# A change to a kernel

A Trainium2 kernel in Tile. Each change is traced through the code before it is run; then its result is given, and at the end why.

## The inputs

From the reference program:

~~~python
D_MODEL = 2048
BATCH = 1
SEQ = 256
DEPTH = 2
HEAD_DIM = 128
ROPE_THETA = 10000.0
BLOCK_Q = 128
EPS = 1e-6
NEG_INF = -1e30
A_HEADS = 8
A_KV_HEADS = 2
IDX_HEADS = 16
IDX_DIM = 128
IDX_TOPK = 256
CONV_CH = 1024
CONV_WIDTH = 31
C_HEADS = 8
N_BRANCH = 3
A_WIDTH = A_HEADS * HEAD_DIM
A_KV_WIDTH = A_KV_HEADS * HEAD_DIM
C_WIDTH = C_HEADS * HEAD_DIM
SPLITS = (A_WIDTH, A_KV_WIDTH, A_KV_WIDTH, A_WIDTH,
          IDX_HEADS * IDX_DIM, IDX_DIM, IDX_HEADS,
          2 * CONV_CH, CONV_CH,
          C_WIDTH, C_WIDTH, C_WIDTH, C_WIDTH,
          N_BRANCH * D_MODEL)
IN_WIDTH = sum(SPLITS)
kernel_name = "hybrid_dsa_conformer_stickbreak_block"
_drawn_inputs = setup_inputs
def setup_inputs(seed: int = 0) -> dict:
    key = jax.random.key(seed)
    ks = jax.random.split(key, 14)
    f32 = jnp.float32
    nrm = lambda k, shape, scale: jax.random.normal(k, shape, f32) * scale
    return {
        "x": nrm(ks[0], (BATCH, SEQ, D_MODEL), 1.0),
        "norm_w": 1.0 + nrm(ks[1], (DEPTH, D_MODEL), 0.02),
        "w_in": nrm(ks[2], (DEPTH, D_MODEL, IN_WIDTH), D_MODEL ** -0.5),
        "conv_w": nrm(ks[3], (DEPTH, CONV_WIDTH, 1, CONV_CH), CONV_WIDTH ** -0.5),
        "conv_b": nrm(ks[4], (DEPTH, CONV_CH), 0.01),
        "conv_ln_w": 1.0 + nrm(ks[5], (DEPTH, CONV_CH), 0.02),
        "conv_ln_b": nrm(ks[6], (DEPTH, CONV_CH), 0.01),
        "w_a_out": nrm(ks[7], (DEPTH, A_WIDTH, D_MODEL), A_WIDTH ** -0.5),
        "w_b_out": nrm(ks[8], (DEPTH, CONV_CH, D_MODEL), CONV_CH ** -0.5),
        "w_c_out": nrm(ks[9], (DEPTH, C_WIDTH, D_MODEL), C_WIDTH ** -0.5),
        "w_out": nrm(ks[10], (DEPTH, D_MODEL, D_MODEL), (2.0 * D_MODEL) ** -0.5),
        "final_norm_w": 1.0 + nrm(ks[11], (D_MODEL,), 0.02),
    }
def setup_inputs(seed=0):
    import zlib
    import numpy as np
    out = dict(_drawn_inputs(seed))
    spreads = {}
    factors = {'norm_w': 4.499, 'conv_b': 8.0, 'conv_ln_w': 8.0, 'conv_ln_b': 8.0, 'final_norm_w': 2.91}
    for name, (base, spread) in spreads.items():
        noise = np.random.default_rng([zlib.crc32(name.encode()), seed]).standard_normal(out[name].shape)
        drawn = base * np.exp(spread * noise) if base else spread * noise
        out[name] = __import__('jax').numpy.asarray(drawn.astype(out[name].dtype))
    for name, factor in factors.items():
        out[name] = (out[name] * factor).astype(out[name].dtype)
    return out
~~~

## The kernel

This version passes the check below. Parts that the changes do not touch are left out, as marked.

~~~python
from contextlib import ExitStack, nullcontext
from functools import partial
import concourse.bass as bass
import concourse.tile as tile
from concourse import mybir
from concourse._compat import with_exitstack
F32 = mybir.dt.float32
F32R = mybir.dt.float32r
U16 = mybir.dt.uint16
AF = mybir.ActivationFunctionType
ALU = mybir.AluOpType
AX = mybir.AxisListType
P = 128
S = 256
NT = S // P
D = 2048
KD = D // P
CW = 1024
KC = CW // P
DEPTH = 2
NH = 8
NIH = 16
TOPK = 64
TAPS = 31
PRE = 2
URGENT = 10 ** 6
EPS = 1e-6
NEG = -1e30
TAKEN = -3e38
RATES = (1.2, 1.1, 2.1)
LEAD = 4
TURN = (8, 8)
EARLY = (4, 6)
LATE = (6, 6)
MERGED = ((3, 7), (3, 6), (3, 5))
FAST = ((0, 0), (0, 1))
SCALE = float(128 ** -0.5)
WI_SCALE = float(16 ** -0.5 * 128 ** -0.5)
O_QA, O_KA, O_VA, O_ZA = 0, 1024, 1280, 1536
O_QI, O_KI, O_WI = 2560, 4608, 4736
O_UA, O_UG, O_ZB = 4752, 5776, 6800
O_QC, O_KC, O_VC, O_ZC, O_G = 7824, 8848, 9872, 10896, 11920
P_CW, P_CB, P_LW, P_LB, P_END = 0, 248, 256, 264, 272
C_NW, C_X, C_ID, C_ONE, C_CB, C_SM, C_UP, C_MEAN, C_COS, C_SIN, C_PR = (
    0, 32, 544, 672, 800, 1056, 1184, 1312, 1440, 1696, 1952)
C_END = C_PR + DEPTH * P_END
@with_exitstack
def trunk(ctx: ExitStack, tc: tile.TileContext, x, xt, w_in, w_a, w_b, w_c, w_out,
          fnw, consts, out):
    nc = tc.nc
    cp = ctx.enter_context(tc.tile_pool(name="consts", bufs=1))
    wp = ctx.enter_context(tc.tile_pool(name="weights", bufs=1))
    sp = ctx.enter_context(tc.tile_pool(name="slots", bufs=1))
    tp = ctx.enter_context(tc.tile_pool(name="temps", bufs=1))
    dp = ctx.enter_context(tc.tile_pool(name="scratch", bufs=1, space=bass.MemoryType.DRAM))
    ap = ctx.enter_context(tc.tile_pool(name="acc", bufs=2, space=bass.MemoryType.PSUM))
    mp = ctx.enter_context(tc.tile_pool(name="mm", bufs=2, space=bass.MemoryType.PSUM))
    cst = cp.tile([P, C_END], F32, name="cst")
    xin = x.rearrange("(t p) d -> p t d", p=P)
    first = [None]
    def queued():
        return tc.issue_after(first[0].ins) if first[0] is not None else nullcontext()
    idle = tp.tile([P, P], F32, tag="dg", bufs=1, name="idle")
    nc.vector.memset(idle, 0.0)
    eps = cp.tile([P, 1], F32, name="eps")
# ... lines 66 to 70 left out
    upper_r, ones_r = (cp.tile([P, P], F32R, name=n) for n in ("upper_r", "ones_r"))
    def heads(a, n):
        return a.unsqueeze(1).to_broadcast([a.shape[0], n, a.shape[-1]])
# ... lines 74 to 76 left out
    uid = [0]
    def nm(s):
        uid[0] += 1
        return f"{s}_{uid[0]}"
    def slot(dt=F32):
        return sp.tile([P, KC, S], dt, tag="s8", bufs=12, name=nm("s8"))
    def big():
        return [slot(), slot()]
    def at(b, k):
        return b[k // KC][:, k % KC, :]
    def parts(n, own=()):
        own = list(own)
        return own + [slot(F32R).rearrange("p (k w) t -> p k w t", w=2) for _ in range(n // 4 - len(own))]
    def part(b, i, k, n=1, ts=slice(0, S)):
        return b[k // 4][:, k % 4:k % 4 + n, i, ts]
    def hi(b, k, n=1, ts=slice(0, S)):
        return part(b, 0, k, n, ts)
    def lo(b, k, n=1, ts=slice(0, S)):
        return part(b, 1, k, n, ts)
    def split_at(b, k, n, src, ts=slice(0, S)):
        split(hi(b, k, n, ts), lo(b, k, n, ts), src)
    def mm_tile():
        return mp.tile([P, 1024], F32, tag="mm", name=nm("mm"))
    def acc_tile():
        return ap.tile([P, 2, 512], F32, tag="acc", name=nm("acc"))
    def t4(dt=F32):
        return tp.tile([P, 1024], dt, tag="t4", bufs=8, name=nm("t4"))
    def ev():
        return tp.tile([P, 512], F32, tag="ev", bufs=3, name=nm("ev"))
    def small(w=16, bufs=8):
        return tp.tile([P, w], F32, tag=f"sm{w}", bufs=bufs, name=nm("sm"))
    waiting = []
    count = [0]
    stages = []
    def advance(e):
        try:
            e[1] = count[0] + next(e[0])
        except StopIteration:
            (stages if e in stages else turns).remove(e)
    turns = []
    def background(mm):
        for e in turns + stages[:2]:
            if e[1] <= count[0]:
                with tc.issue_after(mm.ins):
                    advance(e)
                break
    def settle():
        while turns:
            advance(turns[0])
    def words(slots):
        if slots:
            both = sp.tile([P, 4096], U16, tag="s8", bufs=12, name=nm("s8"))
            return both[:, :2048], both[:, 2048:]
        return tuple(tp.tile([P, 2048], U16, tag="t4", bufs=8, name=nm("t4")) for _ in range(2))
    def turn_in(src, dst, then=None, slots=True, turn=TURN, early=False):
        own, cols = words(slots)
        rows = own.rearrange("p (t w d) -> p t w d", t=NT, w=2)
        s16 = src.bitcast(U16).rearrange("p t (d w) -> p t d w", w=2)
        with tc.high_priority():
            for i in range(2):
                nc.scalar.copy(rows[:, :, i, :], s16[:, :, :, i])
        def steps():
            yield turn[0]
            with tc.high_priority() if turn in MERGED else nullcontext():
                for t in range(NT):
                    nc.sync.dma_start(cols.rearrange("p (g t) -> p g t", g=8)[:, :, t * P:(t + 1) * P],
                                      own[:, t * 1024:(t + 1) * 1024], transpose=True)
            yield turn[1]
            halves_ = cols.rearrange("p (w f t) -> p w f t", w=2, f=4)
            into = own.bitcast(F32).rearrange("p (f t) -> p f t", f=4) if dst is None else dst
            d16 = into.bitcast(U16).rearrange("p f (t w) -> p f t w", w=2)
            bound = turn == LATE or turn in MERGED
            with tc.issue_after(lows[0].ins) if bound else nullcontext(), tc.high_priority() if bound else nullcontext():
                nc.vector.tensor_copy(d16[:, :, :, 1], halves_[:, 1])
            with tc.issue_after(highs[0].ins) if bound else nullcontext(), tc.high_priority() if bound else nullcontext():
                (nc.vector.tensor_copy if early else nc.scalar.copy)(d16[:, :, :, 0], halves_[:, 0])
            if dst is None:
                then(into, cols.bitcast(F32).rearrange("p (f t) -> p f t", f=4))
            elif then is not None:
                then()
        turns.append([steps(), count[0] + 0])
        advance(turns[-1])
    def start(gen):
        stages.append([gen, 0])
    def finish():
        while stages:
            advance(stages[0])
    hold = [False]
    def drain(after):
        if hold[0]:
            return
        while waiting and waiting[0][0] <= 0:
            with tc.issue_after(after.ins):
                for f in waiting.pop(0)[1]:
                    f()
            break
        for it in waiting:
            it[0] -= 1
    def flush():
        while waiting:
            for f in waiting.pop(0)[1]:
                f()
# ... lines 179 to 181 left out
    highs = [None]
    def paced(dst, src):
        mark, copy = small(3, 12), small(5, 4)
        with tc.high_priority():
            nc.scalar.copy(mark, landed[0][:, 0, 0:3])
        seen = nc.gpsimd.tensor_copy(copy[:, :3], mark)
        with tc.issue_after(seen.ins):
            nc.gpsimd.dma_start(dst, src)
    def operands(shape):
        return tuple(wp.tile(shape, F32R, tag=t, bufs=3, name=nm(t)) for t in ("wh", "wl"))
    def load_unit(w, k0, kn, segs, dst=None):
        n = sum(c for _, c in segs)
        raw = wp.tile([P, kn, n], F32, tag="raw", bufs=6, name=nm("raw"))
# ... lines 195 to 214 left out
    def high(u):
        with tc.high_priority():
            highs[0] = nc.scalar.copy(u[1], u[0])
        landed[0] = u[1].bitcast(F32)
    def low(u):
        with tc.high_priority():
            sub = nc.vector.tensor_sub(u[2], u[0], u[1].bitcast(F32))
        lows[0] = sub
        drain(sub)
    def unit(*args, **kw):
        u = load_unit(*args, **kw)
        high(u)
        low(u)
        return u[1:]
    def mult(o, lhsT, rhs, start, stop):
        newest[0] = nc.tensor.matmul(o, lhsT, rhs, start=start, stop=stop, skip_group_check=True)
        return newest[0]
    def chunk_T(w, c0, n, act, nk, t0=0):
        acc = acc_tile()
        nf = n // P
        nt = S - t0
        ku = min(8, 1024 // n)
        for k0 in range(0, nk, ku):
            wh, wl = unit(w, k0, ku, [(c0, n)])
            for k in range(ku):
                both = act[(k0 + k) // 4][:, (k0 + k) % 4, :, t0:]
                for f in range(nf):
                    mult(acc[:, f, :2 * nt].rearrange("p (w t) -> p w t", w=2), wh[:, k, f * P:(f + 1) * P],
                         both, k0 + k == 0, False)
            for k in range(ku):
                for f in range(nf):
                    mm = mult(acc[:, f, :nt], wl[:, k, f * P:(f + 1) * P], hi(act, k0 + k)[:, 0, t0:],
                              False, k0 + k == nk - 1)
            background(mm)
        return acc[:, :nf, :2 * nt]
    def total(acc, dst):
        with tc.high_priority():
            nt = acc.shape[2] // 2
            nc.scalar.copy(dst, acc[:, :, nt:])
            nc.vector.tensor_add(dst, acc[:, :, :nt], dst)
    def summed(acc):
        nf = acc.shape[1]
        v = ev()[:, :nf * acc.shape[2] // 2]
        v3 = v.rearrange("p (f t) -> p f t", f=nf)
        total(acc, v3)
        return v, v3
    def chunk_first(act, units):
        acc = acc_tile()
        for k0 in range(0, KD, 2):
            ks, between = units(k0)
            order = [(n, u) for n in range(3) for u in ks]
            if between:
                order = [(n, u) for u in ks for n in range(2)] + [(2, u) for u in ks]
            for m, (n, (k, w_)) in enumerate(order):
                if m == len(ks) and between:
                    between()
                i, j = ((0, 0), (1, 0), (0, 1))[n]
                for t in range(NT):
                    mm = mult(acc[:, t, :], part(act, i, k)[:, 0, t * P:(t + 1) * P], w_[j],
                              k == 0 and n == 0, k == KD - 1 and n == 2)
            background(mm)
        return acc
    def token_products(accs, n, w_, act, k0, ku, nk, ts):
        for i, j in ((0, 0), (1, 0), (0, 1)):
            for t, acc in zip(ts, accs):
                for k in range(ku):
                    a = part(act, i, k0 + k, 1, slice(t * P, (t + 1) * P))[:, 0, :]
                    mm = mult(acc[:, :n], a, w_[j][:, k, :], k0 + k == 0 and i == 0 and j == 0,
                              k0 + k == nk - 1 and j == 1)
        return mm
    def chunk_steps(w, segs, act, nk, ku=2, whole=False):
        acc = acc_tile()
        n = sum(c for _, c in segs)
        accs = [acc[:, t, :] for t in range(NT)]
        for k0 in range(0, nk, ku):
            background(token_products(accs, n, unit(w, k0, ku, segs), act, k0, ku, nk, range(NT)))
            yield
        return acc if whole else accs
    def chunk_W(w, c0, act):
        acc = acc_tile()
        for k0 in range(0, KD, 2):
            background(token_products([acc[:, t, :] for t in range(NT)], 512, unit(w, k0, 2, [(c0, 512)]), act, k0, 2, KD,
                                      range(NT)))
        return acc
    def chunk_N(*args, **kw):
        steps = chunk_steps(*args, **kw)
        while True:
            try:
                next(steps)
            except StopIteration as e:
                return e.value
    def rsqrt_mean(ssum, n, buf=None):
        w_ = ssum.shape[-1]
        if buf is None:
            buf = small(8)[:, :4 * w_]
        if not isinstance(buf, tuple):
            buf = tuple(buf[:, i * w_:(i + 1) * w_] for i in range(4))
        r, m, a, b = buf
        with tc.high_priority(offset=URGENT):
            nc.scalar.activation(r, ssum, AF.Sqrt, scale=1.0 / n, bias=eps)
            nc.vector.tensor_scalar(m, ssum, 1.0 / n, EPS, op0=ALU.mult, op1=ALU.add)
            nc.vector.reciprocal(r, r)
            nc.vector.tensor_mul(a, r, r)
            nc.vector.scalar_tensor_tensor(b, m, -0.5, a, op0=ALU.mult, op1=ALU.mult)
            nc.vector.scalar_tensor_tensor(r, b, 1.5, r, op0=ALU.add, op1=ALU.mult)
        return r
    def warm_sqrt():
        d = small(1, 2)
        tc.keep_in_program_order(nc.scalar.activation(d, eps, AF.Sqrt))
    def diag_cols(r):
        dg = tp.tile([P, S], F32, tag="dg", bufs=1, name=nm("dg"))
        with tc.high_priority(offset=URGENT):
            for t in range(NT):
                nc.vector.tensor_scalar(dg[:, t * P:(t + 1) * P], ident, r[:, t:t + 1], None, op0=ALU.mult)
        return dg
    def split(h, l, src):
        nc.scalar.copy(h, src)
        nc.vector.tensor_sub(l, src, h.bitcast(F32))
    def pair(n):
        return tuple(tp.tile([P, n], F32R, tag=t, bufs=2, name=nm(t)) for t in ("ph", "pl"))
    def rope(acc, dst):
        a, a3 = summed(acc)
        nh, nt = a3.shape[1:]
        sw = ev()[:, :nh * nt]
        with tc.high_priority():
            nc.scalar.copy(sw[0:64, :], a[64:128, :])
            nc.scalar.copy(sw[64:128, :], a[0:64, :])
            s3 = sw.rearrange("p (h t) -> p h t", h=nh)
            nc.vector.tensor_mul(dst, a3, cos2[:, :nh, S - nt:])
            nc.vector.tensor_mul(s3, s3, sin2[:, :nh, S - nt:])
            nc.vector.tensor_add(dst, dst, s3)
    def sigmoid_of(a):
        sg = ev()
        with tc.high_priority():
            nc.scalar.activation(sg, a, AF.Sigmoid)
        return sg.rearrange("p (h t) -> p h t", h=2)
    def gate(c0, o, b, w, hx, park=None, slots=True, turn=TURN):
        def gated(k, z, v):
            nc.scalar.activation(v, z, AF.Sigmoid)
            nc.vector.tensor_mul(z, v, z)
            nc.vector.tensor_mul(z, z, o[:, k:k + 4, :])
            b.extend(parts(4))
            split_at(b, k, 4, z)
            if park is not None:
                for i in range(k, k + 4, 2):
                    nc.gpsimd.dma_start(park[:, i:i + 2], part(b, slice(0, 2), i, 2))
        for k in range(0, KC, 4):
            turn_in(chunk_W(w, c0 + k * P, hx), None, partial(gated, k), slots, turn)
    def taps(yT, cv, pr, c0, q):
        d = TAPS - 1 - q
        last = d == 0
        o = cv[:, c0:c0 + 4, :] if last else t4().rearrange("p (c t) -> p c t", c=4)
        for i in range(4):
            c = c0 + i
            wq = pr[:, P_CW + c * TAPS + q:P_CW + c * TAPS + q + 1]
            if last:
                nc.scalar.activation(o[:, i, :], yT[:, c, :], AF.Identity, scale=wq,
                                     bias=pr[:, P_CB + c:P_CB + c + 1])
            else:
                nc.scalar.activation(o[:, i, :S - d], yT[:, c, :S - d], AF.Copy, scale=wq)
        if not last:
            to = cv[:, c0:c0 + 4, d:]
            nc.vector.tensor_add(to, to, o[:, :, :S - d])
    def x_squares(xc, ssq, q, ts, offset=URGENT):
        n = xc[0].shape[-1]
        sq = ev()
        with tc.high_priority(offset=offset):
            for xt, t in zip(xc, ts):
                nc.scalar.activation(sq[:, :n], xt, AF.Square, accum_out=ssq[:, t, q:q + 1])
    def x_turn(xc, ps=None, k0=0, k1=4):
        if ps is None:
            ps = mm_tile().rearrange("p (k t) -> p k t", t=S)
        for kk in range(k0, k1):
            for i in range(NT):
                nc.tensor.transpose(ps[:, kk, i * P:(i + 1) * P], xc[:, i, kk * P:(kk + 1) * P], ident)
        return ps
    def x_parts(ps, xn, k, nw, n):
        xT, ux = xn
        xs = xT[k // KC][:, k % KC:k % KC + n, :]
        nc.vector.tensor_mul(xs, ps, nw[:, k:k + n].unsqueeze(2).to_broadcast([P, n, S]))
        split_at(ux, k, n, xs)
    def ssq_total(ssq):
        s = small(2)[:, :ssq.shape[1]]
        with tc.high_priority(offset=URGENT):
            nc.vector.reduce_sum(s, ssq, axis=AX.X)
        return s
    x1 = dp.tile([NT, P, D], F32, name="x1")
    parked = [dp.tile([P, KC, 2, S], F32R, name=f"parked{b}") for b in range(3)]
    gates = [dp.tile([NT, P, D], F32, name=f"gates{b}") for b in range(3)]
    xn = (big(), parts(KD))
    def load_x(k):
        with tc.high_priority(offset=URGENT), queued():
            dma = nc.sync.dma_start(xn[0][k // KC][:, k % KC:k % KC + 2, :], xt[:, k:k + 2, :])
        first[0] = dma
    with tc.high_priority(offset=URGENT):
        for c0, c1 in ((0, C_X + S), (C_X + S, C_ID)):
            nc.scalar.dma_start(cst[:, c0:c1], consts[:, c0:c1])
    warm_sqrt()
    ssq = None
    tail = None
    for layer in range(DEPTH):
        w = w_in[layer]
        nw = cst[:, C_NW + layer * KD:C_NW + (layer + 1) * KD]
        pr = cst[:, C_PR + layer * P_END:C_PR + (layer + 1) * P_END]
        hx = parts(KD)
        xT, ux = xn
        rb = tp.tile([P, S], F32, tag="rb", bufs=1, name=nm("rb"))
        seg = [[(O_UG, 512)], [(O_UA, 512)]]
        with tc.manual_schedule(engines={nc.vector.engine}), ExitStack() as order:
            def x_pair(k, xT=xT, layer=layer):
                if layer == 0 and k == 0:
                    return cst[:, C_X:C_ID].rearrange("p (k t) -> p k t", k=2)
                return xT[k // KC][:, k % KC:k % KC + 2, :]
            def scale_x(i):
                k = i * 2
                xs = x_pair(k)
                if layer:
                    nc.vector.tensor_mul(xs, xs, heads(rb, 2))
                else:
                    for j in range(2):
                        nc.vector.scalar_tensor_tensor(xs[:, j, :], xs[:, j, :], nw[:, k + j:k + j + 1], rb,
                                                       op0=ALU.mult, op1=ALU.mult)
                nc.scalar.copy(hi(hx, k, 2), xs)
            def low_x(i):
                k = i * 2
                xs = x_pair(k)
                nc.vector.tensor_sub(lo(hx, k, 2), xs, hi(hx, k, 2).bitcast(F32))
            def spread(v):
                rps = mm_tile()
                with tc.high_priority(offset=URGENT), tc.issue_after(newest[0].ins):
                    nc.tensor.matmul(rps[:, :S], ones, v, start=True, stop=True)
                nc.scalar.copy(rb, rps[:, :S])
            def roots(v):
                rps = mm_tile()
                with tc.high_priority(offset=URGENT), tc.issue_after(newest[0].ins):
                    for t in range(NT):
                        nc.tensor.matmul(rps[:, t:t + 1], v[:, t * P:(t + 1) * P], ones[:, :1], start=True, stop=True)
                state["r"] = rsqrt_mean(rps[:, :NT], D)
                state["dg"] = diag_cols(state["r"])
            sgs = [ev() for _ in range(2)]
            lag = 1 - layer
            def follow(k0):
# ... lines 457 to 465 left out
                if u == 3:
                    for t in range(NT):
                        nc.scalar.activation(sgs[t], ga[:, t, :], AF.Sigmoid, scale=state["r"][:, t:t + 1])
                return advance_units(k0)
            todo = [(k, 2, seg[0]) for k in range(0, KD, 2)] + [(k, 2, seg[1]) for k in range(0, KD, 2)]
            loaded, ready = [], []
            def load(n=1):
                for _ in range(n):
                    if todo:
                        loaded.append(load_unit(w, *todo.pop(0)))
            def convert(n=1):
                for _ in range(n):
                    if loaded:
                        u = loaded.pop(0)
                        high(u)
                        low(u)
                        ready.append(u)
            def advance_units(k0):
                load()
                convert()
                return next_unit(k0), None
            def next_unit(k0):
                _, wh, wl = ready.pop(0)
                return [(k0 + k, (wh[:, k, :], wl[:, k, :])) for k in range(wh.shape[1])]
            state = {}
            def x_high(k):
                for j in range(k, k + 2):
                    nc.scalar.activation(hi(ux, j)[:, 0, :], x_pair(k)[:, j - k, :], AF.Copy, scale=nw[:, j:j + 1])
            def x_low(k):
                for j in range(k, k + 2):
                    nc.vector.scalar_tensor_tensor(lo(ux, j)[:, 0, :], x_pair(k)[:, j - k, :], nw[:, j:j + 1],
                                                   hi(ux, j)[:, 0, :].bitcast(F32), op0=ALU.mult, op1=ALU.subtract)
# ... lines 498 to 511 left out
            def step(k):
                x_high(k)
                high(loaded[0])
                x_low(k)
                for n in range(2 if k == 2 else 1):
                    if n:
                        high(loaded[0])
                    low(loaded[0])
                    ready.append(loaded.pop(0))
                for q in {4: (0,), 6: (2, 4), 8: (6,), 10: (8,), 12: (10, 12), 14: (14,)}.get(k, ()):
                    x_square(q)
            def start_0(k0):
# ... lines 524 to 540 left out
                    def between():
                        step(2)
                        load_x(6)
                        load()
# ... lines 545 to 553 left out
                state["dg"] = state["sq2"][:, :S]
                nc.vector.tensor_reduce(state["dg"], state["sq"].rearrange("p (k t) -> p t k", t=S), op=ALU.add,
                                        axis=AX.X)
                return advance_units(k0)
            def start_1(k0):
                if k0 == 2:
                    x_parts(x_turn(tail), xn, 12, nw, 4)
                if k0 == 14:
                    state["r"] = rsqrt_mean(ssq_total(ssq), D)
                    state["dg"] = diag_cols(state["r"])
                return advance_units(k0)
            if layer == 0:
                todo[0:2] = [(k, 1, seg[0]) for k in range(4)]
                order.enter_context(tc.manual_schedule(engines={nc.scalar.engine, nc.tensor.engine}))
            else:
                load(PRE)
                convert(PRE)
# ... lines 571 to 573 left out
        with tc.high_priority():
            for i in range(KD // 2 - 1 - lag, KD // 2):
                scale_x(i)
                low_x(i - 1)
            low_x(KD // 2 - 1)
        if layer == 0:
            for d, v in ((upper_r, upper), (ones_r, ones)):
                nc.vector.tensor_copy(d, v)
        yT, cv = slot(), slot()
        for j in range(2):
            u = t4().rearrange("p (t d) -> p t d", t=NT)
            if j == 0:
                for t in range(NT):
                    with tc.high_priority():
                        nc.vector.scalar_tensor_tensor(u[:, t, :], ua[:, t, :], state["r"][:, t:t + 1], sgs[t],
                                                       op0=ALU.mult, op1=ALU.mult)
                del ua
            else:
                g = chunk_W(w, O_UG + 512, hx)
                with tc.high_priority():
                    nc.scalar.activation(u, g, AF.Sigmoid)
                a = chunk_W(w, O_UA + 512, hx)
                with tc.high_priority():
                    nc.vector.tensor_mul(u, a, u)
                del g, a
            def begin(j=j, yT=yT, cv=cv, pr=pr):
                for q in reversed(range(TAPS)):
                    waiting.append([4, [partial(taps, yT, cv, pr, j * 4, q)]])
                    if q % 8 == 0:
                        waiting.append([4, []])
            turn_in(u, yT[:, j * 4:j * 4 + 4, :], begin, turn=(TURN, EARLY)[j == 0], early=True)
        qcT = slot()
        for h in range(0, NH, 4):
            q4 = qcT[:, h:h + 4, :]
            turn_in(chunk_W(w, O_QC + h * P, hx), q4, partial(nc.scalar.mul, q4, q4, SCALE), early=True)
        kcT, vc = slot(), slot()
        for h in range(0, NH, 4):
            turn_in(chunk_W(w, O_KC + h * P, hx), kcT[:, h:h + 4, :], early=True)
        vcr = vc.rearrange("p a b -> p (a b)").rearrange("p (t f) -> p t f", t=NT)
        for j in range(2):
            a = chunk_N(w, [(O_VC + j * 512, 512)], hx, KD)
            for t in range(NT):
                with tc.high_priority():
                    nc.scalar.copy(vcr[:, t, j * 512:(j + 1) * 512], a[t])
        def diag(b):
            return (b[:, :512].rearrange("p (h t) -> p h t", h=2)[:, :, 0:P],
                    b[:, 512:768].rearrange("p (h t) -> p h t", h=2))
        def stick(h0, qcT=qcT, kcT=kcT, vcr=vcr, diag=diag):
            ps = mm_tile()
            for q in range(2):
                nc.tensor.matmul(ps[:, q * S:(q + 1) * S], kcT[:, h0 + q, 0:P], qcT[:, h0 + q, :],
                                 start=True, stop=True)
            for q in range(2):
                nc.tensor.matmul(ps[:, 512 + q * P:512 + (q + 1) * P], kcT[:, h0 + q, P:S],
                                 qcT[:, h0 + q, P:S], start=True, stop=True)
            nk, lb = t4(), t4()
            ab = nc.scalar.activation(nk[:, :768], ps[:, :768], AF.Abs)
            with tc.issue_after(ab.ins):
                nc.scalar.preload_act_table_set("natural_log_exp_and_others")
            nc.scalar.activation(nk[:, :768], nk[:, :768], AF.Exp, scale=-1.0)
            nc.scalar.activation(nk[:, :768], nk[:, :768], AF.Ln, bias=1.0)
            nc.vector.scalar_tensor_tensor(lb[:, :768], ps[:, :768], 0.0, nk[:, :768],
                                           op0=ALU.min, op1=ALU.subtract)
            nc.vector.scalar_tensor_tensor(nk[:, :768], ps[:, :768], 0.0, nk[:, :768],
                                           op0=ALU.max, op1=ALU.add)
            for d in diag(nk):
                nc.vector.tensor_mul(d, d, smask2)
            pr_ = pair(768)
            split(*pr_, nk[:, :768])
            yield 10
            pc = mm_tile()
            for i, v in enumerate(pr_):
                nc.tensor.matmul(pc[:, :512], upper_r, v[:, :512], start=i == 0, stop=False)
            for i, v in enumerate(pr_):
                nc.tensor.matmul(pc[:, :512].rearrange("p (h t) -> p h t", h=2)[:, :, P:S], ones_r,
                                 v[:, 512:768].rearrange("p (h t) -> p h t", h=2), start=False, stop=i == 1)
            for i, v in enumerate(pr_):
                nc.tensor.matmul(pc[:, 512:768], upper_r, v[:, 512:768], start=i == 0, stop=i == 1)
            nc.vector.tensor_sub(lb[:, :768], lb[:, :768], pc[:, :768])
            nc.scalar.activation(lb[:, :768], lb[:, :768], AF.Exp)
            for d in diag(lb):
                nc.vector.tensor_mul(d, d, smask2)
            yield 5
            po = mm_tile()
            for q in range(2):
                vs_ = slice((h0 + q) * P, (h0 + q + 1) * P)
                nc.tensor.matmul(po[:, q * S:(q + 1) * S], vcr[:, 0, vs_], lb[:, q * S:(q + 1) * S],
                                 start=True, stop=False)
                nc.tensor.matmul(po[:, q * S + P:(q + 1) * S], vcr[:, 1, vs_],
                                 lb[:, 512 + q * P:512 + (q + 1) * P], start=False, stop=True)
            nc.scalar.copy(qcT[:, h0:h0 + 2, :], po[:, :512].rearrange("p (h t) -> p h t", h=2))
        settle()
        for h0 in range(0, NH, 2):
            start(stick(h0))
        hold[0] = True
        kk_ = t4()
        kaT = kk_[:, :2 * S].rearrange("p (c t) -> p c t", c=2)
        kiT = kk_[:, 2 * S:3 * S].rearrange("p (c t) -> p c t", c=1)
        rope(chunk_T(w, O_KI, P, hx, KD), kiT)
        va_ = t4(F32R).rearrange("p (i t d) -> p i t d", i=2, t=NT)
        va = [va_[:, i] for i in range(2)]
        wi = small(NT * NIH, 2).rearrange("p (t h) -> p t h", t=NT)
        a = chunk_N(w, [(O_VA, 256), (O_WI, NIH)], hx, KD)
        for t in range(NT):
            with tc.high_priority():
                split(va[0][:, t, :], va[1][:, t, :], a[t][:, :256])
                nc.scalar.mul(wi[:, t, :], a[t][:, 256:256 + NIH], WI_SCALE)
        rope(chunk_T(w, O_KA, 256, hx, KD), kaT)
        qaT = slot()
        def spin(q4):
            for h in range(0, 4, 2):
                a3 = q4[:, h:h + 2, :]
                s3 = ev().rearrange("p (h t) -> p h t", h=2)
                nc.scalar.copy(s3[0:64], a3[64:128])
                nc.scalar.copy(s3[64:128], a3[0:64])
                nc.vector.tensor_mul(a3, a3, cos2)
                nc.vector.tensor_mul(s3, s3, sin2)
                nc.vector.tensor_add(a3, a3, s3)
        for h in range(0, NH, 4):
            turn_in(chunk_W(w, O_QA + h * P, hx), qaT[:, h:h + 4, :], partial(spin, qaT[:, h:h + 4, :]))
        finish()
        qiT = big()
        for b in qiT:
            nc.gpsimd.memset(b[:, :, :TOPK], 0.0)
        for h in range(0, NIH, 2):
            rope(chunk_T(w, O_QI + h * P, 256, hx, KD, TOPK), qiT[h // KC][:, h % KC:h % KC + 2, TOPK:])
        hold[0] = False
        bias = {}
        def index(t, qiT=qiT, kiT=kiT, wi=wi, bias=bias):
            n = (t + 1) * P
            cb = cst[:, C_CB + S - n:C_CB + S]
            sc = tp.tile([P, S], F32, tag="sc", bufs=2, name=nm("sc"))
            bs = tp.tile([P, S], F32, tag="bias", bufs=2, name=nm("bias"))
            for g in range(NIH // 4):
                ps = mm_tile()
                for q in range(4):
                    hd = g * 4 + q
                    nc.tensor.matmul(ps[:, q * n:(q + 1) * n], at(qiT, hd)[:, t * P:(t + 1) * P],
                                     kiT[:, 0, :n], start=True, stop=True)
                rl = t4()
                nc.scalar.activation(rl[:, :4 * n], ps[:, :4 * n], AF.Relu)
                for q in range(4):
                    hd = g * 4 + q
                    nc.vector.scalar_tensor_tensor(sc[:, :n], rl[:, q * n:(q + 1) * n], wi[:, t, hd:hd + 1],
                                                   cb if hd == 0 else sc[:, :n], op0=ALU.mult, op1=ALU.add)
                yield 2
            for _ in range(TOPK // 8):
                m8 = small(8)
                nc.vector.max(m8, sc[:, :n])
                nc.vector.match_replace(sc[:, :n], m8, sc[:, :n], TAKEN)
            nc.vector.tensor_scalar(bs[:, :n], sc[:, :n], -2e38, NEG, op0=ALU.is_gt, op1=ALU.mult)
            nc.vector.tensor_tensor(bs[:, :n], bs[:, :n], cb, op=ALU.min)
            bias[t] = bs
        for t in range(NT):
            start(index(t))
        def early(b, j):
            a = chunk_N(w, [(O_G + b * D + j * 512, 512)], hx, KD)
            sg_ = t4().rearrange("p (t d) -> p t d", t=NT)
            with tc.high_priority():
                for t in range(NT):
                    nc.scalar.activation(sg_[:, t, :], a[t], AF.Sigmoid)
            nc.gpsimd.dma_start(gates[b][:, :, j * 512:(j + 1) * 512].rearrange("t p d -> p t d"), sg_)
        for j in range(0, 2):
            early(1, j)
        finish()
        def attend(t, c, qaT=qaT, kaT=kaT, va=va, bias=bias):
            n = (t + 1) * P
            ts_ = slice(t * P, (t + 1) * P)
            ps = mm_tile()
            for q in range(4):
                nc.tensor.matmul(ps[:, q * n:(q + 1) * n], qaT[:, c * 4 + q, ts_], kaT[:, c, :n],
                                 start=True, stop=True)
            lg = t4()
            l3 = lg[:, :4 * n].rearrange("p (h s) -> p h s", h=4)
            nc.vector.scalar_tensor_tensor(l3, ps[:, :4 * n].rearrange("p (h s) -> p h s", h=4), SCALE,
                                           heads(bias[t][:, :n], 4), op0=ALU.mult, op1=ALU.add)
            mx, sm = small(4), small(4)
            nc.vector.tensor_reduce(mx, l3, op=ALU.max, axis=AX.X, negate=True)
            for q in range(4):
                nc.scalar.activation(l3[:, q, :], l3[:, q, :], AF.Exp, bias=mx[:, q:q + 1],
                                     accum_out=sm[:, q:q + 1])
            nc.vector.reciprocal(sm, sm)
            nc.vector.tensor_mul(l3, l3, sm.unsqueeze(2).to_broadcast([P, 4, n]))
            own, cols = words(False)
            rows = own.rearrange("p (s w q k) -> p s w q k", s=NT, w=2, q=4)
            s16 = l3.bitcast(U16).rearrange("p q (s k w) -> p s q k w", k=P, w=2)
            for s in range(t + 1):
                for i in range(2):
                    nc.scalar.copy(rows[:, s, i], s16[:, s, :, :, i])
            yield 4
            for s in range(t + 1):
                    nc.sync.dma_start(cols.rearrange("p (g t) -> p g t", g=8)[:, :, s * P:(s + 1) * P],
                                      own[:, s * 1024:(s + 1) * 1024], transpose=True)
            yield 5
            c16 = cols.rearrange("p (w q s k) -> p w s q k", w=2, q=4, s=NT)
            into = own.bitcast(F32)[:, :4 * n]
            d16 = into.bitcast(U16).rearrange("p (s q k w) -> p s q k w", q=4, k=P, w=2)
            for s in range(t + 1):
                with tc.issue_after(lows[0].ins):
                    nc.vector.tensor_copy(d16[:, s, :, :, 1], c16[:, 1, s])
                with tc.issue_after(highs[0].ins):
                    nc.scalar.copy(d16[:, s, :, :, 0], c16[:, 0, s])
            ph, pl = pair(1024)
            split(ph[:, :4 * n], pl[:, :4 * n], into)
            yield 3
            po = mm_tile()
            for s in range(t + 1):
                for i, (u, v) in enumerate(((va[0], ph), (va[0], pl), (va[1], ph))):
                    nc.tensor.matmul(po[:, :512], u[:, s, c * P:(c + 1) * P], v[:, s * 512:(s + 1) * 512],
                                     start=s == 0 and i == 0, stop=s == t and i == 2)
            nc.scalar.copy(qaT[:, c * 4:c * 4 + 4, ts_], po[:, :512].rearrange("p (h t) -> p h t", h=4))
        for t in range(NT):
            for c in range(2):
# ... lines 787 to 790 left out
        def conv_norm(cv=cv, pr=pr):
            work = t4()
            def fold(w_, first, second):
                w4 = w_.rearrange("p (c t) -> p c t", c=4)
                nc.vector.tensor_add(w4, first, second)
                nc.vector.tensor_add(w_[:, :512], w_[:, :512], w_[:, 512:])
                nc.vector.tensor_add(w_[:, :S], w_[:, :S], w_[:, S:2 * S])
                return w_[:, :S]
            s1 = fold(work, cv[:, :4, :], cv[:, 4:, :])
            yield 3
            ps = mm_tile()
            nc.tensor.matmul(ps[:, :S], mean_w, s1, start=True, stop=True)
            sq = [t4().rearrange("p (c t) -> p c t", c=4) for _ in range(2)]
            for i in range(2):
                cs = cv[:, i * 4:i * 4 + 4, :]
                nc.vector.tensor_sub(cs, cs, heads(ps[:, :S], 4))
                nc.scalar.activation(sq[i], cs, AF.Square)
            s2 = fold(work, *sq)
            yield 6
            vs = mm_tile()
            nc.tensor.matmul(vs[:, :S], mean_w, s2, start=True, stop=True)
            r = rsqrt_mean(vs[:, :S], 1, t4())
            for i in range(2):
                cs = cv[:, i * 4:i * 4 + 4, :]
                nc.vector.tensor_mul(cs, cs, heads(r, 4))
                sg = t4()
                for c in range(4):
                    cc = i * 4 + c
                    lw, lb = pr[:, P_LW + cc:P_LW + cc + 1], pr[:, P_LB + cc:P_LB + cc + 1]
                    nc.scalar.activation(sg[:, c * S:(c + 1) * S], cs[:, c, :], AF.Sigmoid, bias=lb, scale=lw)
                    nc.vector.tensor_scalar(cs[:, c, :], cs[:, c, :], lw, lb, op0=ALU.mult, op1=ALU.add)
                nc.vector.tensor_mul(cs, cs, sg.rearrange("p (c t) -> p c t", c=4))
        start(conv_norm())
        gate(O_ZC, qcT, [], w, hx, parked[2])
        gb = []
        gate(O_ZB, cv, gb, w, hx, slots=False, turn=LATE)
        finish()
        fast = FAST
        mix = [slot(F32R).rearrange("p a b -> p (a b)").rearrange("p (k i t) -> p k i t", k=KC, i=2)
               for _ in range(4)]
        def mixtures():
            for h in range(2):
                f = []
                for u in range(2):
                    v = t4().rearrange("p (k t) -> p k t", k=4)
                    nc.vector.tensor_add(v, hx[2 * u + h][:, :, 0, :].bitcast(F32), hx[2 * u + h][:, :, 1, :].bitcast(F32))
                    f.append(v)
                (a11, a21), (a12, a22) = ((v[:, :, :P], v[:, :, P:]) for v in f)
                m1, m2 = (t4().rearrange("p (n k t) -> p n k t", n=2, k=4) for _ in range(2))
                yield 1
                for n, (o, x_, y_, op) in enumerate((
                        (m1[:, 0], a21, a22, ALU.subtract), (m1[:, 1], m1[:, 0], a11, ALU.subtract),
                        (m2[:, 0], a12, m1[:, 1], ALU.add), (m2[:, 1], a11, a21, ALU.subtract))):
                    nc.vector.tensor_tensor(o, x_, y_, op=op)
                    split(mix[n][:, 4 * h:4 * h + 4, 0, :], mix[n][:, 4 * h:4 * h + 4, 1, :], o)
                    yield 1
        start(mixtures())
        gate(O_ZA, qaT, [], w, hx, parked[0], slots=False, turn=LATE)
        finish()
        mg = [v.rearrange("p a b -> p (a b)").rearrange("p (j t d) -> p j t d", j=2, t=NT) for v in big()]
        def turn(j, mg=mg):
            yield 3
            ps = mm_tile().rearrange("p (k t) -> p k t", t=S)
            for kk in range(4):
                for t in range(NT):
                    nc.tensor.transpose(ps[:, kk, t * P:(t + 1) * P], mg[j // 2][:, j % 2, t, kk * P:(kk + 1) * P],
                                        ident)
            mx[j], = parts(4)
            with tc.high_priority():
                split_at(mx, j * 4, 4, ps)
        mx = [None] * 4
        def turned(j, z, v):
            split_at(mx, j * 4, 4, z)
        back = []
        def unpark(b):
            g = parts(KC)
            back.extend(partial(paced, g[k // 4][:, k % 4], parked[b][:, k]) for k in range(KC))
            return g
# ... lines 869 to 902 left out
        def mixed(n):
            return lambda i, k: mix[n][:, k, i, :]
        def plain(t, k0):
            return lambda i, k: part(hx, i, k0 + k, 1, slice(t * P, (t + 1) * P))[:, 0, :]
        def product(o, act, u, w_):
            for n, (i, j) in enumerate(((0, 0), (1, 0), (0, 1))):
                for k in range(2):
                    mult(o, act(i, 2 * u + k), w_[j][:, k, :], u == 0 and n == 0 and k == 0, u == 3 and n == 2 and k == 1)
        def summands(a_, b_, op=ALU.add, dst=None):
            o = t4().rearrange("p (k c) -> p k c", k=2) if dst is None else dst
            with tc.high_priority(), tc.issue_after(lows[0].ins):
                nc.vector.tensor_tensor(o, a_, b_, op=op)
            return o
        def halves(src):
            u = (src, *operands([P, 2, 512]))
            high(u)
            low(u)
            return u[1:]
        def strassen(b, jj):
# ... lines 922 to 925 left out
            for u in range(4):
                def block(k0, c):
                    return load_unit(w, k0 + 2 * u, 2, [(c0 + c, 512)], dst=(None, None))[0]
# ... lines 929 to 935 left out
                s6 = tp.tile([P, 1024], F32, tag=("ph", "pl")[u % 2], bufs=2, name=nm("s6")).rearrange(
# ... lines 937 to 979 left out
        for _ in plainly:
# ... lines 981 to 1001 left out
        def residual(c0, n):
            xc = t4()[:, :NT * n].rearrange("p (t d) -> p t d", t=NT)
            if layer == 0:
                nc.sync.dma_start(xc, xin[:, :, c0:c0 + n])
            else:
                nc.sync.dma_start(xc, x1[:, :, c0:c0 + n].rearrange("t p d -> p t d"))
            return xc
# ... lines 1009 to 1023 left out
        def store_x(xc, c0):
            if not last:
                n = xc.shape[-1]
                nc.scalar.dma_start(x1[:, :, c0:c0 + n].rearrange("t p d -> p t d"), xc)
# ... lines 1028 to 1078 left out
def kernel(x, norm_w, w_in, conv_w, conv_b, conv_ln_w, conv_ln_b, w_a_out, w_b_out, w_c_out, w_out,
# ... lines 1080 to 1083 left out
    def col(a, k):
        return np.asarray(a).reshape(DEPTH, k, P).transpose(2, 0, 1)
# ... lines 1086 to 1095 left out
    for name, a in ins.items():
        a = np.ascontiguousarray(a)
        arrays[f"in_{name}_dram"] = a
        args.append(nc.dram_tensor(f"in_{name}_dram", a.shape, mybir.dt.from_np(a.dtype), kind="ExternalInput").ap())
    args.append(nc.dram_tensor("out_0_dram", (S, D), F32, kind="ExternalOutput").ap())
# ... lines 1101 to 1105 left out
~~~

## The check

Each version is built for the chip and then run in the instruction-level simulator with its race detector on. The run must end, and the outputs must be finite and agree with the reference within bounds. A version can fail by a data race, a semaphore race, a deadlock, NaN or inf, wrong values, a read of memory that it has not written, or a refusal by the build. The simulator fills memory that was never written with NaN and refuses most reads of bytes that still belong to an earlier tile. Tile gives a tile its slot at its first write; tiles of one tag take their slots in the order in which the code first writes them, while other ready work may be reordered; a deadlock over slots is found when the kernel is built. The race detector takes semaphore waits and drains, with what follows from them, as order. Queue order serves between TensorE's matmuls and transposes, except in the row-tile case below; on another engine it does not order a compute instruction's write after an earlier compute instruction's read, whatever the distance. It also counts as data races, when nothing orders them, two engines on one PSUM bank and 32-partition quadrant, reads included; two matmuls from different row tiles of one tiling mode into one bank and quadrant; and two Pool instructions in which different Q7 cores both read or both write the same 16 partitions, the cores being counted from each operand's start partition. A wait on an engine's compute instruction covers its earlier compute instructions. Most reads of SBUF or PSUM bytes last written under another tensor's name are refused, padding included.

## Change 1, to the kernel above

~~~diff
--- before.py
+++ after.py
@@ -332,9 +332,10 @@
         nc.vector.tensor_sub(l, src, h.bitcast(F32))
     def pair(n):
         return tuple(tp.tile([P, n], F32R, tag=t, bufs=2, name=nm(t)) for t in ("ph", "pl"))
-    def rope(acc, dst):
+    def rope(acc, dst, halves=None):
         a, a3 = summed(acc)
         nh, nt = a3.shape[1:]
+        dst = a3 if dst is None else dst
         sw = ev()[:, :nh * nt]
         with tc.high_priority():
             nc.scalar.copy(sw[0:64, :], a[64:128, :])
@@ -343,11 +344,8 @@
             nc.vector.tensor_mul(dst, a3, cos2[:, :nh, S - nt:])
             nc.vector.tensor_mul(s3, s3, sin2[:, :nh, S - nt:])
             nc.vector.tensor_add(dst, dst, s3)
-    def sigmoid_of(a):
-        sg = ev()
-        with tc.high_priority():
-            nc.scalar.activation(sg, a, AF.Sigmoid)
-        return sg.rearrange("p (h t) -> p h t", h=2)
+            if halves is not None:
+                halves(dst)
     def gate(c0, o, b, w, hx, park=None, slots=True, turn=TURN):
         def gated(k, z, v):
             nc.scalar.activation(v, z, AF.Sigmoid)
@@ -668,8 +666,8 @@
         hold[0] = True
         kk_ = t4()
         kaT = kk_[:, :2 * S].rearrange("p (c t) -> p c t", c=2)
-        kiT = kk_[:, 2 * S:3 * S].rearrange("p (c t) -> p c t", c=1)
-        rope(chunk_T(w, O_KI, P, hx, KD), kiT)
+        ki = t4(F32R)[:, :2 * S].rearrange("p (i c t) -> p i c t", i=2, c=1)
+        rope(chunk_T(w, O_KI, P, hx, KD), None, partial(split, ki[:, 0], ki[:, 1]))
         va_ = t4(F32R).rearrange("p (i t d) -> p i t d", i=2, t=NT)
         va = [va_[:, i] for i in range(2)]
         wi = small(NT * NIH, 2).rearrange("p (t h) -> p t h", t=NT)
@@ -678,6 +676,10 @@
             with tc.high_priority():
                 split(va[0][:, t, :], va[1][:, t, :], a[t][:, :256])
                 nc.scalar.mul(wi[:, t, :], a[t][:, 256:256 + NIH], WI_SCALE)
+        wp_ = small(NIH // 2 + 1, 2)[:, :NIH // 2]
+        wf = wi[:, 0, :].rearrange("p (g q) -> p g q", q=2)
+        nc.scalar.copy(wp_[0:64], wf[64:128, :, 0])
+        nc.scalar.copy(wp_[64:128], wf[64:128, :, 1])
         rope(chunk_T(w, O_KA, 256, hx, KD), kaT)
         qaT = slot()
         def spin(q4):
@@ -692,40 +694,70 @@
         for h in range(0, NH, 4):
             turn_in(chunk_W(w, O_QA + h * P, hx), qaT[:, h:h + 4, :], partial(spin, qaT[:, h:h + 4, :]))
         finish()
-        qiT = big()
-        for b in qiT:
-            nc.gpsimd.memset(b[:, :, :TOPK], 0.0)
+        qa2 = slot(F32R).rearrange("p a b -> p (a b)").rearrange("p (i h t) -> p i h t", i=2, h=NIH)
+        qb2 = [slot(F32R).rearrange("p a b -> p (a b)").rearrange("p (h t) -> p h t", h=NIH) for _ in range(2)]
+        def query_parts(h, v):
+            split(qa2[:, 0, h:h + 2, :], qa2[:, 1, h:h + 2, :], v[:, :, :TOPK])
+            split(qb2[0][:, h:h + 2, :], qb2[1][:, h:h + 2, :], v[:, :, TOPK:])
         for h in range(0, NIH, 2):
-            rope(chunk_T(w, O_QI + h * P, 256, hx, KD, TOPK), qiT[h // KC][:, h % KC:h % KC + 2, TOPK:])
+            rope(chunk_T(w, O_QI + h * P, 256, hx, KD, TOPK), None, partial(query_parts, h))
         hold[0] = False
         bias = {}
-        def index(t, qiT=qiT, kiT=kiT, wi=wi, bias=bias):
-            n = (t + 1) * P
-            cb = cst[:, C_CB + S - n:C_CB + S]
+        def chosen(sc, bs, cb):
+            for _ in range(TOPK // 8):
+                m8 = small(8)[-sc.shape[0]:]
+                nc.vector.max(m8, sc)
+                nc.vector.match_replace(sc, m8, sc, TAKEN)
+            nc.vector.tensor_scalar(bs, sc, -2e38, NEG, op0=ALU.is_gt, op1=ALU.mult)
+            nc.vector.tensor_tensor(bs, bs, cb, op=ALU.min)
+        three = ((0, 0), (0, 1), (1, 0))
+        def index_near(qa2=qa2, ki=ki, wp_=wp_, bias=bias):
+            cb = cst[:, C_CB + P:C_CB + S]
+            sc = tp.tile([P, S], F32, tag="sc", bufs=2, name=nm("sc"))
+            bs = tp.tile([P, S], F32, tag="bias", bufs=2, name=nm("bias"))
+            nc.vector.tensor_copy(sc[:, :P], cb)
+            nc.vector.memset(sc[:TOPK, :P], 0.0)
+            for g in range(2):
+                ps = mm_tile()
+                for q in range(4):
+                    h = g * 8 + q * 2
+                    for n, (i, j) in enumerate(three):
+                        nc.tensor.matmul(ps[:, q * P:(q + 1) * P], qa2[:, i, h:h + 2, :], ki[:, j, 0, :P],
+                                         start=n == 0, stop=n == 2)
+                rl = t4()
+                nc.scalar.activation(rl[:, :4 * P], ps[:, :4 * P], AF.Relu)
+                for q in range(4):
+                    nc.vector.scalar_tensor_tensor(sc[:, :P], rl[:, q * P:(q + 1) * P],
+                                                   wp_[:, g * 4 + q:g * 4 + q + 1], sc[:, :P],
+                                                   op0=ALU.mult, op1=ALU.add)
+                yield 2
+            near, even = sc[TOPK:, :P], sc[TOPK:, P:]
+            nc.scalar.copy(even, sc[:TOPK, :P])
+            nc.vector.tensor_add(near, near, even)
+            nc.vector.tensor_copy(bs[:TOPK, :P], cb[:TOPK])
+            chosen(near, bs[TOPK:, :P], cb[TOPK:])
+            bias[0] = bs
+        def index_far(qb2=qb2, ki=ki, wi=wi, bias=bias):
+            cb = cst[:, C_CB:C_CB + S]
             sc = tp.tile([P, S], F32, tag="sc", bufs=2, name=nm("sc"))
             bs = tp.tile([P, S], F32, tag="bias", bufs=2, name=nm("bias"))
             for g in range(NIH // 4):
                 ps = mm_tile()
                 for q in range(4):
-                    hd = g * 4 + q
-                    nc.tensor.matmul(ps[:, q * n:(q + 1) * n], at(qiT, hd)[:, t * P:(t + 1) * P],
-                                     kiT[:, 0, :n], start=True, stop=True)
+                    for n, (i, j) in enumerate(three):
+                        nc.tensor.matmul(ps[:, q * S:(q + 1) * S], qb2[i][:, g * 4 + q, :], ki[:, j, 0, :],
+                                         start=n == 0, stop=n == 2)
                 rl = t4()
-                nc.scalar.activation(rl[:, :4 * n], ps[:, :4 * n], AF.Relu)
+                nc.scalar.activation(rl, ps, AF.Relu)
                 for q in range(4):
                     hd = g * 4 + q
-                    nc.vector.scalar_tensor_tensor(sc[:, :n], rl[:, q * n:(q + 1) * n], wi[:, t, hd:hd + 1],
-                                                   cb if hd == 0 else sc[:, :n], op0=ALU.mult, op1=ALU.add)
+                    nc.vector.scalar_tensor_tensor(sc, rl[:, q * S:(q + 1) * S], wi[:, 1, hd:hd + 1],
+                                                   cb if hd == 0 else sc, op0=ALU.mult, op1=ALU.add)
                 yield 2
-            for _ in range(TOPK // 8):
-                m8 = small(8)
-                nc.vector.max(m8, sc[:, :n])
-                nc.vector.match_replace(sc[:, :n], m8, sc[:, :n], TAKEN)
-            nc.vector.tensor_scalar(bs[:, :n], sc[:, :n], -2e38, NEG, op0=ALU.is_gt, op1=ALU.mult)
-            nc.vector.tensor_tensor(bs[:, :n], bs[:, :n], cb, op=ALU.min)
-            bias[t] = bs
-        for t in range(NT):
-            start(index(t))
+            chosen(sc, bs, cb)
+            bias[1] = bs
+        start(index_near())
+        start(index_far())
         def early(b, j):
             a = chunk_N(w, [(O_G + b * D + j * 512, 512)], hx, KD)
             sg_ = t4().rearrange("p (t d) -> p t d", t=NT)
~~~

### Trace

1. The hunks in order.
 - `rope` gains `halves` and, with `dst=None`, works in place on `a3` (tag `ev`, 3 buffers).
 - `sigmoid_of` goes.
 - `kiT` leaves `kk_`. `ki` is a new `t4` (F32R, [128, 2, 1, 256]), filled by `split`.
 - `wp_` is a new `small(9, 2)` tile, filled by two ScalarE copies that shift partitions.
 - `qiT = big()` (two `s8` slots) and its memsets go. `qa2` plus two `qb2` take three `s8` slots.
 - `index(t)` becomes `index_near` and `index_far`, with three F32R products per score.

2. In-place `rope`. Does `tensor_mul(dst, a3, cos2...)` destroy `a` before the half swap reads it? Both `nc.scalar.copy(sw[...], a[...])` lines precede it in code, so the write is tracked as following those reads. Input and output start at the same element. The Trainium skill's Vector page gives `tensor_tensor` no two-port mode, so the split-half overlap hazard is absent. Closed.

3. Shapes of the parts. For QI, `nt` = 192 and v is [128, 2, 192]. `v[:, :, :64]` is tokens 64..127, going to `qa2[:, i, h:h+2, :]`. `v[:, :, 64:]` is [128, 2, 128], going to `qb2[i][:, h:h+2, :]`. 2·16·64 = 2048 and 16·128 = 2048 fill each slot exactly. Over h = 0, 2, ..., 14 every head is written. Closed.

4. Head folding. `qa2[:, i, h:h+2, :]` gives 128 stationary columns: head h on partitions 0..63, head h+1 on 64..127. With h = g*8+q*2 the pair is g*4+q, running 0..7, which matches the `wp_` column. `wp_[0:64]` holds even heads and `wp_[64:128]` odd heads, both from `wf[64:128]`, tokens 64..127. The columns are contiguous (head step 64). Closed on the printed shapes.

5. PSUM. `index_near` uses 512 columns, one bank. `index_far` uses 1024, two banks. Each group of three ends before the next group's `start=True` in that bank. The start clears written-bits and leaves data, so earlier sums stay. No other group is open in that tile. Closed.

6. `sc` and `bs`. `tensor_copy(sc[:, :P], cb)` and `memset(sc[:TOPK, :P], 0.0)` write everything the accumulation reads. `even` is written on partitions 64..127 before `tensor_add(near, near, even)`, whose inputs start on the same partition. `bs[:TOPK]` takes the causal bias, correct for rows with at most 64 keys; `chosen` writes the rest. `m8` covers partitions 64..127 for the near case. Values and written bytes close.

7. Tag `t4`, 8 buffers. `ki` adds one tile living until `index_far` ends. With two sticks running: `kk_`, `ki`, `va_` plus two pairs of `nk`, `lb` make 7. In the index phase `rl` dies before each `yield`. Fits.

8. Tag `s8`, 12 buffers. Is there room for a third query slot? At the QI chunks the holders are:
 - `hx`: 4.
 - `qcT`: 1, read later by `gate(O_ZC, qcT, ...)`.
 - `cv`: 1.
 - `yT`: 1 if convolution taps remain.
 - `words(True)` of pending QA turns: 1 each.
 - `qaT`: 1 from its first write.
 `kcT` and `vc` end with the sticks at `finish()`.

9. Do taps remain? Each `begin` queues 31 taps and 4 blanks, 35 entries. `drain` pops at most one per `low`. Counting units from the j=0 turn at 0: it completes at 10, and pops run from about 15. Chunks up to VC end at 64 (16 UG/UA, 16 QC, 16 KC, 16 VC), so about 50 of 70 entries are gone. Then `hold[0] = True` stops `drain` until after the QI loop. About 20 entries remain, all from the second half, so `yT` is live throughout QI.

10. QA turns. The increment of `count` is unprinted (probably in `load_unit`, partly left out). The yields and eight-unit chunks suit one per unit, which is assumed. With the first QA turn at c, its DMA goes at c+8 and its last step at c+16. The second turn starts at c+8 and ends at c+24. `finish()` advances only `stages`, so both turns are pending. `chunk_T` at n = 256 has `ku` = 4, hence 4 units per chunk.

11. First writes in code order:
 - c+12: the first QI `rope` calls `query_parts` and writes `qa2`, `qb2[0]`, `qb2[1]`. Live: 4 + `qcT` + `cv` + `yT` + 2 word slots + 3 = 12. All slots are full.
 - c+16: the last `background` of the second QI chunk finishes QA turn 0, and `nc.vector.tensor_copy(d16[:, :, :, 1], halves_[:, 1])` is `qaT`'s first write. That is a thirteenth tile.
 The old code had 2 query slots: 11, then 12 with `qaT`. That agrees with `bufs=12` passing.

12. Can a slot come free for `qaT`? The turn's own words slot is the source of that copy, so it frees only afterwards. The second words slot also empties only into `qaT`. `qa2` and `qb2` wait for the index stages, started after all of QI. `hx`, `qcT` and `cv` are read much later. `yT` waits for taps issued behind `early`'s units.

13. Could reordered ready work reach those taps or the index first? `then()` runs `spin`, which takes `s3 = ev()` and writes it from `qaT`. This comes in code before the second QI rope's `ev` tiles. Tiles of one tag are first written in code order, so that rope cannot write its `ev` tiles before `spin`'s. Its accumulator is then not released. With two `acc` buffers later QI chunks stop, weight buffers stop turning over, and the units before index and taps never complete. The loop closes: `qaT` needs a slot, the slot needs index or taps, those need the ropes, the ropes need `spin`, and `spin` needs `qaT`.

14. Remaining places. `sigmoid_of` has no printed caller left. `wp_` adds tens of bytes. `chosen`'s closing operations follow the old ones.

15. The arithmetic and written bytes close. The fault met first is thirteen live `s8` tiles for twelve slots, with `ev` order sealing the cycle. It recurs on every schedule if `count` moves one per unit; a faster count would finish QA turn 0 first and just fit. The forecast is a slot deadlock found when the kernel is built.

Verdict before the run: it deadlocks (chance of passing: 24 in 100).

### Result

The version deadlocked.

~~~text
DeadlockException: Deadlock detected!
Tile s8_402_2401 (needed by I-2979, InstTensorCopy from kernel.py::152) is waiting for a slot of tag 's8' of pool 'slots' (bufs=12); all of that tag's slots are held by s8_10_101, s8_11_102, s8_137_854, s8_440_2597, s8_468_2769, s8_471_2784, s8_472_2785, s8_473_2786, s8_80_536, s8_81_537, s8_8_99, s8_9_100.
Tile wh_532_3177 (needed by I-3180, InstTensorCopy from kernel.py::217) is waiting for a slot of tag 'wh' of pool 'weights' (bufs=3); all of that tag's slots are held by wh_523_3111, wh_526_3133, wh_529_3155.
Tile acc_521_3109 (needed by I-3116, InstMatmult from kernel.py::230) is waiting for a slot of tag 'acc' of pool 'acc' (bufs=2); all of that tag's slots are held by acc_489_2889, acc_506_3005.
Tile raw_557_3350 (needed by I-3353, InstDMACopy from kernel.py::207) is waiting for a slot of tag 'raw' of pool 'weights' (bufs=6); all of that tag's slots are held by raw_531_3176, raw_537_3212, raw_542_3248, raw_545_3270, raw_548_3292, raw_554_3328.
If the tiles on a line above must be live at the same time, raise bufs= for their tag or give some of them another tag.
  line 1133, in kernel: with tile.TileContext(nc) as tc:
~~~

## Trying a fix

Steps 8 to 13 found it. `s8_402_2401` is `qaT`, wanted by I-2979 at line 152. Twelve holders match step 11: `hx` 8 to 11, `yT`/`cv` 80 and 81, `qcT` 137, QA words 440 and 468, new query slots 471 to 473.

~~~diff
--- before.py
+++ after.py
@@ -695,4 +695,5 @@
             turn_in(chunk_W(w, O_QA + h * P, hx), qaT[:, h:h + 4, :], partial(spin, qaT[:, h:h + 4, :]))
         finish()
+        settle()
         qa2 = slot(F32R).rearrange("p a b -> p (a b)").rearrange("p (i h t) -> p i h t", i=2, h=NIH)
         qb2 = [slot(F32R).rearrange("p a b -> p (a b)").rearrange("p (h t) -> p h t", h=NIH) for _ in range(2)]
~~~

`settle()` puts both QA turns, and so the first write of `qaT`, before any query slot is written. At `qaT` the count is at most 12, `kcT` and `vc` included; then both word slots and those two come free, leaving 8, and the three query slots make 11. `spin` also keeps its `ev` order. The remaining risks are top-k choices made from three F32R products instead of F32 ones, and slot demand in left-out lines. Chance of passing: 73 in 100.

The patched version passed the check.

The build completes and the check passes, so the slot deadlock is gone and the products in three parts stay within bounds; the patched version was not run on a chip. The patch cures the fault. `settle()` changes the order of the code: the first QA turn's last step, and the second turn's transposes and last step, are no longer written between QI units. The change keeps all its lines.

## Why change 1 failed

The deciding rule is the check's: a tile takes its slot at its first write, and tiles of one tag are first written in code order. `qaT` is declared before the query slots but first written in the deferred last step of `turn_in`. Before the change `qiT` took two slots, so `qaT` was the twelfth and still fitted.

On a chip. The build stops while the instructions are being ordered, so no program exists and nothing reaches a chip.

The trace in hindsight. The forecast was right, by the real cause, and step 11 decided it. Two details are false, and neither changes the outcome. Step 1 says that both ScalarE copies into `wp_` shift partitions; only the first does, and `nc.scalar.copy(wp_[64:128], wf[64:128, :, 1])` stays on partitions 64..127. Step 11 rightly names the vector copy as the first write in code order; the message reports the ScalarE copy on line 152, which writes the same tile. Step 10 ends the second QA turn at c+24; `background` advances one entry per call and turn 0 takes the call at c+16, so by that count the second turn's DMA goes at c+17 and its last step at c+25.

Step 10 rested on a guess, that `count` moves one per unit, its increment being unprinted. The result fits it: I-2979 falls between acc_489_2889 and acc_506_3005, likely the second and third QI chunks. Step 9's claim that `yT` stays live is borne out by the list of holders. Step 13's chain is borne out by the waits for `acc`, `wh` and `raw`, though the message does not name `ev`. Step 15 left a doubt about a faster count; the build settles it for this kernel.

To carry over. When a change takes one more slot from a shared tag, list the live tiles at each later first write of that tag, including tiles declared earlier but first written by a deferred step such as `turn_in`'s last one.
